# A change to a kernel

A Trainium2 kernel in Tile. Each change is traced through the code before it is run; then its result is given, and at the end why.

## The inputs

From the reference program:

~~~python
D_MODEL = 2048
BATCH = 1
SEQ = 512
DEPTH = 2
N_MIXERS = 2
N_FOX_LAYERS = (DEPTH + 1) // 2
N_RET_LAYERS = DEPTH // 2
FOX_HEAD_DIM = 128
FOX_HEADS = D_MODEL // FOX_HEAD_DIM
FOX_WIDTH = FOX_HEADS * FOX_HEAD_DIM
FOX_BLOCK = 128
FOX_IN_COLS = 4 * FOX_WIDTH + FOX_HEADS
RET_QK_DIM = 256
RET_HEADS = D_MODEL // RET_QK_DIM
RET_V_DIM = 2 * RET_QK_DIM
RET_QK_WIDTH = RET_HEADS * RET_QK_DIM
RET_V_WIDTH = RET_HEADS * RET_V_DIM
RET_CHUNK = 128
RET_IN_COLS = 2 * RET_QK_WIDTH + 2 * RET_V_WIDTH
ROPE_BASE = 10000.0
LN_EPS = 1e-5
GN_EPS = 1e-6
QK_EPS = 1e-6
DEEPNORM_ALPHA = (2.0 * DEPTH) ** 0.25
DEEPNORM_BETA = (8.0 * DEPTH) ** -0.25
kernel_name = "fox_retnet_interleaved_deepnorm"
_drawn_inputs = setup_inputs
def setup_inputs(seed: int = 0) -> dict:
    key = jax.random.key(seed)
    ks = jax.random.split(key, 10)
    std_in = D_MODEL ** -0.5
    fox_col_scale = jnp.ones((FOX_IN_COLS,), jnp.float32).at[2 * FOX_WIDTH:3 * FOX_WIDTH].set(DEEPNORM_BETA)
    ret_col_scale = jnp.ones((RET_IN_COLS,), jnp.float32).at[
        2 * RET_QK_WIDTH:2 * RET_QK_WIDTH + RET_V_WIDTH].set(DEEPNORM_BETA)
    x = jax.random.normal(ks[0], (BATCH, SEQ, D_MODEL), jnp.float32)
    fox_w_in = jax.random.normal(ks[1], (N_FOX_LAYERS, D_MODEL, FOX_IN_COLS), jnp.float32) * std_in * fox_col_scale
    fox_b_f = 3.0 + 0.5 * jax.random.normal(ks[2], (N_FOX_LAYERS, FOX_HEADS), jnp.float32)
    fox_q_gain = 1.0 + 0.02 * jax.random.normal(ks[3], (N_FOX_LAYERS, FOX_HEAD_DIM), jnp.float32)
    fox_k_gain = 1.0 + 0.02 * jax.random.normal(ks[4], (N_FOX_LAYERS, FOX_HEAD_DIM), jnp.float32)
    fox_w_out = (jax.random.normal(ks[5], (N_FOX_LAYERS, FOX_WIDTH, D_MODEL), jnp.float32)
                 * (FOX_WIDTH ** -0.5) * DEEPNORM_BETA)
    ret_w_in = jax.random.normal(ks[6], (N_RET_LAYERS, D_MODEL, RET_IN_COLS), jnp.float32) * std_in * ret_col_scale
    ret_w_out = (jax.random.normal(ks[7], (N_RET_LAYERS, RET_V_WIDTH, D_MODEL), jnp.float32)
                 * (RET_V_WIDTH ** -0.5) * DEEPNORM_BETA)
    ln_gain = 1.0 + 0.02 * jax.random.normal(ks[8], (DEPTH, D_MODEL), jnp.float32)
    ln_bias = 0.02 * jax.random.normal(ks[9], (DEPTH, D_MODEL), jnp.float32)
    return {"x": x, "fox_w_in": fox_w_in, "fox_b_f": fox_b_f, "fox_q_gain": fox_q_gain,
            "fox_k_gain": fox_k_gain, "fox_w_out": fox_w_out, "ret_w_in": ret_w_in,
            "ret_w_out": ret_w_out, "ln_gain": ln_gain, "ln_bias": ln_bias}
def setup_inputs(seed=0):
    import zlib
    import numpy as np
    out = dict(_drawn_inputs(seed))
    spreads = {}
    factors = {'fox_b_f': 55.256, 'fox_q_gain': 31.324, 'fox_k_gain': 87.062}
    for name, (base, spread) in spreads.items():
        noise = np.random.default_rng([zlib.crc32(name.encode()), seed]).standard_normal(out[name].shape)
        drawn = base * np.exp(spread * noise) if base else spread * noise
        out[name] = __import__('jax').numpy.asarray(drawn.astype(out[name].dtype))
    for name, factor in factors.items():
        out[name] = (out[name] * factor).astype(out[name].dtype)
    return out
~~~

## The kernel

This version passes the check below. Parts that the changes do not touch are left out, as marked.

~~~python
from contextlib import ExitStack
from functools import partial
from itertools import zip_longest
import numpy as np
import concourse.bass as bass
import concourse.tile as tile
from concourse import mybir
from concourse.masks import make_identity, make_causal_mask
from concourse._compat import with_exitstack
F32 = mybir.dt.float32
F32R = mybir.dt.float32r
I32 = mybir.dt.int32
AF = mybir.ActivationFunctionType
ALU = mybir.AluOpType
P = 128
D = 2048
S = 512
KT = D // P
ST = S // P
FH = 16
RH = 8
# ... lines 22 to 28 left out
HOME = {"a11": ("f0", "f1"), "s1": ("f2", "f3"), "a12": ("f4", "f5"), "s2": ("f6", "f7"), "s4": ("f8", "f9"),
        "s3": ("f10", "f11"), "a22": ("f12", "f13"), "a21": ("f10", "f11")}
# ... lines 31 to 33 left out
        at = [(c + p.startswith("+"), p.strip("+"), c) for c in range(n) for p in g]
        return [x[1:] for x in sorted(at, key=lambda x: x[0])]
    return [x for g in groups for x in of(g)]
FIRST = (("p2",), ("p1",))
REST = (("p5",), ("p6",), ("p3", "p7"), ("p4",))
ORDER = (("p1", "+p5"), ("p6",), ("p3", "p7"), ("p2", "p4"))
# ... lines 40 to 42 left out
BOTH = [(k, n, c, m) for k in (1, 2) for c in range(2) for n in range(2) for m in range(2)]
# ... lines 44 to 48 left out
SHARES = {"p3": "p7", "p2": "p4"}
# ... lines 50 to 59 left out
class Order:
    def __init__(self):
        self.free = dict(RINGS)
# ... lines 63 to 68 left out
        self.line = []
        self.at = self.loaded = self.added = self.split = 0
    def take(self, ring):
        assert self.free[ring] > 0, ring
        self.free[ring] -= 1
    def give(self, ring, after=0):
        if after:
            self.later.append((self.now + after, ring))
        elif ring == "mmp" and not self.soon(self.due):
            self.emptied.append(self.due)
        else:
            self.free[ring] += 1
# ... lines 81 to 91 left out
    def spawn(self, steps, rank=2):
        task = dict(steps=steps, last=self.now - 1, rank=rank)
        try:
            task["need"] = next(steps)
        except StopIteration:
            return
        at = sum(t["rank"] <= rank for t in self.tasks)
        self.tasks.insert(at, task)
# ... lines 100 to 104 left out
    def each(self, forced, rank):
        went = False
        for task in list(self.tasks):
# ... lines 108 to 110 left out
            if self.now < task["last"] + n.get("wait", 1) or not n.get("until", lambda: True)():
# ... lines 112 to 128 left out
    time = 0.0
    most = LIMIT
    def require(self, met):
        for _ in range(400):
            if met():
                return
            self.time = 2.7
            self.turn()
            self.debt = [max(0.0, d - 2.7) for d in self.debt]
            self.step(True, 1) or self.step(True)
        raise AssertionError("never met")
    def push(self, block):
        block.at = len(self.line)
        self.line.append(block)
        while len(self.line) - self.at > 9:
            self.slot()
# ... lines 145 to 152 left out
    def slot(self):
        i, n = self.at, len(self.line)
        self.turn()
        self.debt = [max(0.0, d - self.time) for d in self.debt]
        self.time = (2.72 if self.line[i].u.wide else 2.88) * self.line[i].part
        if i:
# ... lines 159 to 164 stand in the diff
                self.split_one()
            self.debt[0] += self.line[self.added].add()
            self.added += 1
        while self.split <= min(i + 2, n - 1):
            self.split_one()
        while self.loaded < min(i + 9, n) and all(self.free[r] >= k for r, k in self.line[self.loaded].rings().items()):
            self.line[self.loaded].load()
            self.loaded += 1
        b = self.line[i]
        self.require(b.ready)
        b.multiply()
        self.most = (LIMIT[0], 2.4) if b.p == "p6" and b.last else (2.9, LIMIT[1]) if getattr(b, "turned", False) else LIMIT
        self.step()
        self.at += 1
    def split_one(self):
        b = self.line[self.split]
        if b.before:
            b.before()
        if getattr(b, "parts", 1) == 1:
            self.require(b.ready)
        if b.split():
            self.debt[0] += 1.14
            self.debt[1] += 0.97
        self.split += 1
def need(dve=0.0, act=0.0, pe=0.0, wait=1, until=lambda: True, **rings):
    return dict(dve=dve, act=act, pe=pe, wait=wait, until=until, rings=rings)
@with_exitstack
def trunk(ctx: ExitStack, tc: tile.TileContext, xq, x, fb_f, columns, wf_in, narrow, wide, ln_g, ln_b, rot, decay,
# ... lines 193 to 195 left out
    pool = ctx.enter_context(tc.tile_pool(name="sb", bufs=1))
    psum = ctx.enter_context(tc.tile_pool(name="ps", bufs=1, space=bass.MemoryType.PSUM))
    dram = ctx.enter_context(tc.tile_pool(name="dr", bufs=1, space=bass.MemoryType.DRAM))
    o = Order()
    spawn, take, give, free, require = o.spawn, o.take, o.give, o.free, o.require
# ... lines 201 to 204 left out
    def sb2(name):
        return pool.tile([P, 512], F32, name=name, tag="tmp", bufs=4)
# ... lines 207 to 209 left out
    def raw8(tag):
        return pool.tile([P, 8, 256], F32, name="raw", tag=tag)
    def mmp():
        take("mmp")
        return psum.tile([P, 512], F32, name="mmp", tag="mmp", bufs=2)
# ... lines 215 to 232 left out
        for _ in rsqrt_steps(*args, steps=False):
            pass
    def rsqrt_steps(dst, src, n, scale, eps, aside=None, steps=True):
# ... lines 236 to 254 left out
        for _ in range(3):
# ... lines 256 to 259 left out
    def split(src, h, l):
        nc.scalar.activation(h, src, AF.Copy)
        nc.vector.tensor_sub(l, src, f32(h))
# ... lines 263 to 267 left out
    def new_form(name):
        forms[name] = [pool.tile([P, 8, 256], F32R, name=name, tag=t) for t in home[name]]
        ready[name] = set()
    def split_form(name, src, k0, k1, es=slice(None), whole=True):
        split(src, *(t[:, k0:k1, es] for t in forms[name]))
        if whole:
            ready[name].update(range(k0, k1))
    banks = ["b0", "b1", "b2"]
    stock, whose = ["st0", "st1", "st2"], {}
# ... lines 277 to 283 left out
        yield need(until=lambda: "room" in stock and free["y0"])
# ... lines 285 to 288 left out
    def lend(tag, over):
        yield need(**{tag: 1})
        take(tag)
        stock.append(tag)
        give("st")
        yield need(until=lambda: fox.get(over) and tag in stock and free["st"])
        stock.remove(tag)
        take("st")
        give(tag)
    def in_room(i, shape):
        n = int(np.prod(shape[1:]))
        letters = "abcd"[:len(shape) - 1]
        cut = dict(zip(letters, shape[1:]))
        return room[0][:, i, :n].rearrange(f"p ({' '.join(letters)}) -> p {' '.join(letters)}", **cut)
    def new_raw(shape):
        require(lambda: free["st"])
        take("st")
        tag = stock.pop(0)
        t = in_room(1, shape) if tag == "room" else pool.tile(shape, F32, name="w_raw", tag=tag)
# ... lines 308 to 313 stand in the diff
        def __init__(self, w, n, sink, rows=True, u2="k0", p1="k0"):
            self.w, self.n, self.sink, self.rows, self.u2, self.p1 = w, n, sink, rows, u2, p1
            self.wide = w is wide
# ... lines 317 to 327 stand in the diff
            if self.tags is None:
                x, z, y = banks
                if self.between:
                    x, z = z, x
                if self.early:
# ... lines 333 to 348 stand in the diff
            if self.wide or what == "u2":
                tag = {"p1": self.p1, "p2": "k0", "p5": self.p5}.get(what, self.u2) if self.wide else self.u2
                t = self.kept_tile(tag)
                if self.wide:
# ... lines 353 to 377 left out
        def after(self, p):
# ... lines 379 to 384 left out
                nc.vector.tensor_add(k["p2"][0], k["p2"][0], b["x"])
# ... lines 386 to 398 left out
                nc.vector.tensor_add(k["p1"][0], b["y"], k["p1"][0])
# ... lines 400 to 405 left out
                nc.vector.tensor_sub(k["u2"][0], b["z"], k["u2"][0])
# ... lines 407 to 409 left out
            if p == "p7" and self.early:
                self.sink(1, 1, b["x"], lambda: None, part=1, sign=-1)
                self.sink(1, 0, b["x"], lambda: self.leave("x"), part=0)
            elif p == "p7":
                nc.vector.tensor_sub(k["p5"][0], k["p5"][0], b["x"])
                o.debt[0] += cost
                self.hand(1, 1, "p5")
            if p == "p4" and not self.early:
                self.sink(1, 0, b["x"], lambda after=0: self.leave("x"))
            if p == "p4" and self.early and not self.last:
# ... lines 420 to 430 stand in the diff
            self.leaves, self.last = leaves, last
            order = blocks_of(self.blocks, *order)
            i = order.index(("p3", self.blocks - 1)) if ("p3", 0) in order else 0
            if order[i + 1:i + 3] == [("p7", self.blocks - 1), ("p4", 0)]:
                order[i:i + 2] = order[i + 1], order[i]
            for i, (p, c) in enumerate(order):
                if c == 0 and p in inside:
                    inside[p]()
                shares = i + 1 < len(order) and order[i + 1] == (SHARES.get(p), c)
# ... lines 440 to 450 stand in the diff
        def __init__(self, unit, p, c, e, shares, shared, then_block, then_product, turned=False):
            self.u, self.p, self.c, self.e = unit, p, c, e
            self.shares, self.shared = shares, shared
            self.then_block, self.then_product = then_block, then_product
            self.done = False
            u = unit
            self.chain = p in ("p1", "p5") and c not in u.chain
            if self.chain:
                u.chain[c] = None
# ... lines 460 to 466 stand in the diff
                self.quarter = {"p2": "21", "p3": "22", "p4": "21", "p5": "12", "p6": "22", "p7": "12"}[p]
            if p == "p7" and shared:
                self.quarter = "12"
            assert p != "p7" or shared or turned or self.later
            u.of[p, c] = self
        @property
        def follows(self):
            p = {"p5": "p1", "p6": "p5", "p4": "p6"}.get(self.p)
            return -1 if p is None or self.sums or self.comes or self.again else self.u.of[p, self.c].at
# ... lines 476 to 499 stand in the diff
                u.lent[p, c] = self.t
            if self.later and c >= u.by_dma:
                return 0.0
            elif self.later:
                t = u.lent["p3", c]
                nc.vector.tensor_add(t, t, self.t)
                end_raw(self.t)
            elif p == "p7":
# ... lines 508 to 512 left out
                nc.vector.tensor_add(u.chain[c], u.chain[c], u.lent["p3", c])
# ... lines 514 to 520 left out
        def split(self):
            u, p, c = self.u, self.p, self.c
            if c in u.kept_w and p == "p4":
                self.w = u.kept_w[c]
                return False
            if self.later and u.last:
                for x in ((0,), (), (1,), (2, 3))[c]:
                    u.of["p4", x].split()
                    o.debt[0] += 1.14
                    o.debt[1] += 0.97
            if self.sums:
                raw = u.summed.pop((p, c))
            elif p in ("p1", "p5", "p6", "p4"):
                raw = u.chain[c]
            elif u.once and p in ("p3", "p7"):
                raw = u.lent["p3", c]
            else:
                if self.turned and p == "p3":
                    self.t = u.lent.pop((p, c))
                raw = self.t
            if u.last and p == "p4":
                if c % 2 == 0:
                    u.wide_w = [sb8(f"w_{j}", home["a12" if c == 0 else "s2"][i], F32R)
                                              for i, j in enumerate("hl")]
# ... lines 545 to 556 stand in the diff
                u.add_12(c)
            if u.once and p == "p6":
                u.summed["p4", c] = raw
            if u.early and p == "p6" or u.once and not u.early and p == "p3":
                raw = u.summed["p4", c]
                nc.gpsimd.dma_start(raw.rearrange("p a b -> p (a b)"), u.source("21", c), accum_op=ALU.add)
            return True
# ... lines 564 to 590 left out
    def multiply(u, bank, a, w, c, new, end, es=(0, 1)):
        n = u.shape[1]
        for k in range(n):
            for e in es:
                cut = slice(e * P, (e + 1) * P)
# ... lines 596 to 600 left out
    class Plain:
        def __init__(self, w, n, sink, tags, rows=True, kind="a"):
            self.w, self.n, self.sink, self.rows, self.tags, self.kind = w, n, sink, rows, tags, kind
            self.wide = w is wide
            self.shape = [P, 2, 512] if self.wide else [P, 4, 256]
            self.blocks = 8 // self.shape[1]
            self.left = {(m, n): 2 * self.blocks for m in range(2) for n in range(2)}
            self.bank, self.pair, self.users = {}, {}, {}
        def run(self, order, then={}, before={}, ahead={}, halves={}):
            for i, b in enumerate(order):
                same = last if i and order[i - 1][:3] == b[:3] else None
                last = PlainBlock(self, *b, same, then.get(i), before.get(i), ahead.get(i))
                if i in halves:
                    last.parts, last.halves = 2, halves[i]
                o.push(last)
        def left_half(self):
            return all(self.left[1, n] <= self.blocks for n in range(2))
        def accumulator(self, m, n):
            at = (m, n) if self.wide else m
            if callable(self.tags):
                self.tags = self.tags()
            if self.wide or m not in self.pair:
                tag = self.tags[at]
                require(lambda: free[tag])
                take(tag)
                self.pair[at] = psum.tile([P, 2, 512], F32, name="acc", tag=tag)
                self.users[at] = 1 if self.wide else 2
            t = self.pair[at]
            return t if self.wide else t[:, n].rearrange("p (e n) -> p e n", e=2)
        def leave_after(self, at, after=0):
            self.leave(*at)
        def leave(self, m, n):
            at = (m, n) if self.wide else m
            self.users[at] -= 1
            if self.users[at] == 0:
                give(self.tags[at])
    class PlainBlock:
        def __init__(self, unit, k, n, c, m, same, then, before, ahead, parts=1):
            self.parts = parts
            self.part = 1
            self.u, self.k, self.n, self.c, self.m = unit, k, n, c, m
            self.same, self.then, self.before, self.ahead = same, then, before, ahead
            self.done = False
            self.follows = -1
            self.p = f"b{k}{n}"
        def rings(self):
            return {} if self.same else {"st": 1}
# ... lines 648 to 656 left out
        def pieces(self):
            t, n = self.t.rearrange("p a b -> p (a b)"), 1024 // self.parts
            for i in range(self.parts):
                cut = slice(i * n, i * n + n)
# ... lines 661 to 668 left out
        def split(self):
            if self.same:
                self.w = self.same.w
                return False
            self.w = [pool.tile(self.u.shape, F32R, name=f"w_{j}", tag=f"w_{j}", bufs=3) for j in "hl"]
            if self.parts > 1:
                self.split_both()
            else:
                split(self.t, *self.w)
            end_raw(self.t)
            return True
# ... lines 680 to 689 left out
        def finish(self):
            u, m = self.u, self.m
            if u.wide or all(u.left[m, n] == 0 for n in range(2)):
                for at in ((m, self.n),) if u.wide else ((m, 0), (m, 1)):
                    if u.left[at] == 0 and at in u.bank:
                        u.sink(*at, u.bank.pop(at), partial(u.leave_after, at))
            if self.then:
                self.then()
    aq = {}
    def new_quarters(m):
        for q, t in (("11", home["s4"][0]), ("12", home["s4"][1])) if m == 0 else (("21", "g0"), ("22", "g2")):
            aq[q] = raw8(t)
# ... lines 702 to 708 stand in the diff
                yield need(dve=1.14, act=0.97, until=lambda: (q, c) in there)
                if c == 0:
                    new_form("a" + q)
                split_form("a" + q, cut(q, c), 4 * c, 4 * c + 4)
        yield need(g1=1)
        take("g1")
        t = raw8("g1")
        t = t[:, :4], t[:, 4:]
        for name in ("s1", "s2"):
            for c in range(2):
                yield need(dve=1.14, until=lambda: {("21", c), ("22", c)} <= there)
                if c == 0:
                    new_form(name)
                if name == "s1":
                    nc.vector.tensor_sub(t[c], cut("21", c), cut("22", c))
                else:
                    nc.vector.tensor_sub(t[c], t[c], cut("11", c))
                yield need(dve=1.14, act=0.97)
                split_form(name, t[c], 4 * c, 4 * c + 4)
# ... lines 728 to 735 stand in the diff
            yield need(dve=1.14)
            nc.vector.tensor_sub(cut("21", c), cut("11", c), cut("21", c))
        new_form("s4")
        for c in range(2):
# ... lines 740 to 751 stand in the diff
           for f in (("a11", "a12", "a21", "a22") if i == 0 else FORM.values())} for i in range(3)]
    z_norm = [dram.tile([P, D], F32, name=f"z_norm{s}") for s in range(ST)]
    z_res = {(s, c): dram.tile([P, 512], F32, name=f"z_res{s}{c}") for s in range(ST) for c in range(4)}
    given = [0, 0]
    def give_forms(i, half, m, at, y, ny):
        for f, sign, more in GIVES[half, m]:
            kw = dict(accum_op=ALU.add) if more else {}
# ... lines 759 to 761 left out
        yield need(until=lambda: given[0] >= heads and any(free[t] for t in tags))
# ... lines 763 to 768 left out
        yield need(dve=1.14, act=0.97, wait=4)
# ... lines 770 to 774 left out
        at = {}
# ... lines 776 to 800 left out
        take = lambda *names: lambda: spawn(fetch_forms(i, names))
# ... lines 802 to 816 left out
    def load_x(q, c, parts=1):
        for i in range(parts):
            n = 1024 // parts
            t = aq[q][:, 4 * c:4 * c + 4].rearrange("p a b -> p (a b)")
            nc.sync.dma_start(t[:, i * n:i * n + n], xq[int(q[0]) - 1, int(q[1]) - 1, c, :, i * n:i * n + n])
            yield
    def split_x(q, c, parts=1):
        if c == 0:
            new_form("a" + q)
        for i in range(parts):
            k = 4 * c + 4 // parts * i, 4 * c + 4 // parts * (i + 1)
# ... lines 828 to 833 stand in the diff
        wf = tmp("wf")[:, :KT * FH].rearrange("p (k h) -> p k h", k=KT)
        nc.sync.dma_start(wf, wf_in)
        nc.sync.dma_start(cols, columns)
        nc.sync.dma_start(bf, fb_f.rearrange("a h -> h a"))
        yield need(dve=2.0, act=0.8, wait=4, until=lambda: len(ready.get("a22", ())) == 8 and free["g2"])
# ... lines 839 to 843 left out
        for src, n, at in ((wf, KT, 0), (ws, 8, KT)):
# ... lines 845 to 859 left out
        yield need(act=0.6, tmp=1)
        sums = tmp("sums")[:2 * FH]
        nc.scalar.activation(sums, ps[:2 * FH], AF.Copy)
        nc.vector.tensor_add(fold, ident[:2 * FH, :FH], ident[:2 * FH, FH:2 * FH])
        yield need(pe=0.9)
        nc.tensor.matmul(ps[:FH], fold, sums, start=True, stop=True, skip_group_check=True)
        give("tmp")
        rows = sb8("fg", "g2")[:FH]
        f, a, u, c = (rows[:, i] for i in range(4))
        yield need(act=0.5)
        nc.scalar.activation(f, ps[:FH], AF.Identity, bias=bf)
        give("mmp")
        yield need(act=1.5, dve=0.4, until=lambda: fox.get("wide"))
        nc.scalar.activation(a, f, AF.Abs)
        nc.scalar.activation(a, a, AF.Exp, scale=-1.0)
        nc.vector.tensor_scalar(u, a, 1.0, None, op0=ALU.add)
        yield need(act=0.6, dve=1.2, wait=0)
        nc.scalar.activation(c, u, AF.Ln)
        nc.vector.tensor_scalar(u, u, -1.0, None, op0=ALU.add)
        nc.vector.tensor_sub(a, a, u)
        yield need(dve=2.0, wait=0)
        nc.vector.tensor_add(c, c, a)
        nc.vector.tensor_scalar(f, f, 0.0, None, op0=ALU.min)
        yield need(dve=1.2, wait=0)
        nc.vector.tensor_tensor_scan(u, f, c, 0.0, op0=ALU.add, op1=ALU.subtract)
        fox["rows"] = dram.tile([FH, S], F32, name="c_rows")
        nc.sync.dma_start(fox["rows"], u)
        give("g2", 3)
        fox["forgot"] = True
    class Pair:
        def __init__(self, i):
            self.i = i
            self.raw = None
            self.have = self.stored = self.scored = 0
            self.quick = i >= 6
            self.tags = HOME["s2"] if i == 7 else ("g0", "g1")
            spare = HOME["s1"][0], HOME["s4"][0]
            self.room = {6: (("d0", "g2"), spare), 7: (HOME["a11"], ("d0", "g2"))}.get(i, [("d0", "g2")] * 2)
        def take(self, m, n, tile, done):
            def copy():
                yield need(act=0.5, until=self.has_room)
                if self.raw is None:
                    self.new_raw()
                    self.new_sums()
                nc.scalar.activation(self.raw[m][:, :, n * 256:(n + 1) * 256], tile, AF.Copy)
                yield need(act=1.2)
                self.squares(m, n, tile, 0)
                done()
                self.have += 1
            spawn(copy(), 0)
        def has_room(self):
            return self.raw or fox["emptied"] == self.i and free["in0"] and free["in1"]
        def new_raw(self):
            take("in0")
            take("in1")
            self.raw = [pool.tile([P, 2, 512], F32, name="qk_raw", tag=f"in{i}") for i in range(2)]
# ... lines 916 to 923 left out
        def take_both(self, other, m, n, tile, done):
            def copy():
# ... lines 926 to 932 left out
                to = other.parked[m][:, :, n * 256:(n + 1) * 256]
# ... lines 934 to 959 left out
        def normed(self):
            yield need(until=lambda: self.have == 4 and fox["norms"] == self.i)
            raw = [self.raw[s // 2][:, s % 2] for s in range(ST)]
# ... lines 963 to 983 left out
            def to_parts(t, s):
                parts = [(gain, t[:, i:i + 2], *(p[:, i:i + 2, s * P:(s + 1) * P] for p in self.qk))
# ... lines 986 to 1017 left out
        def head(self, i):
# ... lines 1019 to 1026 left out
            yield need(wait=3, until=lambda: fox["norms"] > self.i and fox["heads"] == head and o.soon(self.due))
# ... lines 1028 to 1123 left out
            for t in range(0 if self.quick else 8):
# ... lines 1125 to 1128 left out
                if products:
# ... lines 1130 to 1132 left out
                    ahead = free["mmp"] and free["tmp"] >= full
# ... lines 1134 to 1151 left out
                if 1 <= t < 4:
                    yield need(wait=wait, tmp=int(not (products and ahead)), **least_cost(t - 1))
# ... lines 1154 to 1190 left out
            if head >= 12:
                yield need(dve=0.8, act=1.2, until=lambda: fox.get("late"), k2=int(head == 12))
                if head == 12:
                    take("k2")
                    fox["kept"] = pool.tile([P, 4, 256], F32, name="y_raw", tag="k2")
# ... lines 1196 to 1226 left out
    pairs = [Pair(i) for i in range(8)]
    qk = {i: Unit(narrow, 1 + j, pairs[i].take) for j, i in enumerate((5, 6))}
    both = {i: Unit(wide, 18 + j, partial(pairs[i].take_both, pairs[i + 1]), u2="k2") for j, i in enumerate((1, 3))}
    vg = [Unit(wide, g, gate_and_value(g), u2="k2") for g in range(4)]
    new_quarters(0)
    new_quarters(1)
    def core(i):
# ... lines 1234 to 1252 stand in the diff
    qk[5].run(then={"p4": partial(core, 5)})
    vg[3].run()
    qk[6].run(then={"p4": partial(core, 6), "p7": lambda: other_homes()})
    def fetch(name, *tags):
# ... lines 1257 to 1263 left out
        home.update(x21=home["s3"], a11=(HOME["s1"][1], HOME["s4"][1]), s1=(HOME["s1"][0], HOME["s4"][0]),
                    s4=HOME["a11"])
# ... lines 1266 to 1280 left out
    def late():
        for name in ("a12", "a22"):
            new_form(name)
        fox["late"] = True
        core(7)
        for name in ("a12", "a22"):
            spawn(fetch_half(name, 0, ("k0", "k1"), False))
        spawn(sums_again(0, "k0", "k1", "in0"))
        spawn(sums_again(4, "k0", "k2", "in1"))
# ... lines 1290 to 1295 left out
        yield need(until=lambda: given[0] >= 12 and (c == 0 or 0 in differences), **{t1: 1, t3: 1})
# ... lines 1297 to 1303 left out
        yield need(dve=1.14, wait=3)
        nc.vector.tensor_sub(d, d, a)
        differences[c] = d
        yield need(dve=1.14, until=lambda: c == 0 or given[0] == FH)
        b = fox["kept"] if c else b
        nc.vector.tensor_sub(a, a, b)
        yield need(dve=1.14, act=0.97, f2=1, f8=1)
# ... lines 1311 to 1314 left out
        yield need(dve=1.14)
        nc.vector.scalar_tensor_tensor(b, b, -1.0, d, op0=ALU.mult, op1=ALU.subtract)
        yield need(dve=1.14, act=0.97, f6=1, f7=1)
# ... lines 1318 to 1321 left out
        yield need(dve=1.14, act=0.97, wait=5, f0=1, f1=1)
# ... lines 1323 to 1336 left out
    Plain(narrow, 3, pairs[7].take, two_banks, kind="x").run(
        BOTH, then={len(BOTH) // 2 - 1: lambda: spawn(fetch("a21", "k2", "k0", "k1")), len(BOTH) - 1: late})
    zt = {}
    st = {}
# ... lines 1341 to 1379 left out
    def add_z(u, scale, src, order, held=3):
        got, steps = loads_of(src, u, order, held) if order else rows_of(src, u)
        def sink(m, n, tile, done, part=None, es=(0, 1), sign=1):
            plus = nc.vector.tensor_add if sign > 0 else nc.vector.tensor_sub
            def add():
# ... lines 1385 to 1391 left out
                for e in es:
                    s = 2 * m + e
                    if part in (0, None):
                        yield need(dve=1.2, wait=once * (1 - e), until=lambda: (m, n, e) in got and o.now - got[m, n, e][1] >= 2)
# ... lines 1396 to 1416 left out
        for _ in range(3):
# ... lines 1418 to 1432 left out
        yield need(dve=2.6, until=lambda: quarters[2 * m] == quarters[2 * m + 1] == 4)
# ... lines 1434 to 1457 left out
        ps, i, last, made = {}, 0, None, []
# ... lines 1459 to 1511 left out
    held = Plain(wide, 4, sink, last_banks)
    held.run(HELD[:24], then={8: lambda s=steps: spawn(s(), 1)})
    def columns_again():
        home.update(a12=home["s2"], s2=home["a12"])
# ... lines 1516 to 1520 left out
        home.update(s3=home["s1"], a21=home["s1"], s1=home["s3"])
        spawn(differences_again())
    sink, steps = add_z(1, ALPHA, x_rows, None)
    apart = Unit(wide, 5, sink)
    add_12 = {c: partial(apart.add_12, c) for c in range(4)}
    apart.run(APART, leaves=True, inside={"p7": lambda: held.run(HELD[24:], then=add_12)},
              then={5: lambda s=steps: spawn(s(), 1), "p2": lambda: give("sums"), "p6": all_but_last,
                    "p3": columns_again, "p4": lambda: spawn(to_columns(1), 1)})
    INNER = [0, 512, 896, 1152]
    class Head:
# ... lines 1531 to 1562 left out
        def attend(self):
# ... lines 1564 to 1571 left out
            yield need(wait=3, until=lambda: self.have == 4 and all(free[t] for t in tags_qk + tags + ("d0",)))
# ... lines 1573 to 1620 left out
            while i < ST or last:
                cost = sum(dve(n(k)) for _, k in last)
                yield need(dve=cost, act=sum(act(n(k)) for x, k in last if x == "split"), pe=1.2, wait=wait,
# ... lines 1624 to 1737 left out
        yield need(tmp=3)
        t, g, b = (tmp(n) for n in ("z_in", "ln_g", "ln_b"))
        nc.sync.dma_start(t, z_norm[s][:, cs])
        for v, src in ((g, ln_g), (b, ln_b)):
            nc.sync.dma_start(v, src[0:1, cs].to_broadcast([P, 512]))
        yield need(dve=0.6, wait=3)
        nc.vector.scalar_tensor_tensor(t, t, ALPHA, g, op0=ALU.mult, op1=ALU.mult)
        give("tmp")
        yield need(dve=0.6)
        nc.vector.scalar_tensor_tensor(t, b, ALPHA, t, op0=ALU.mult, op1=ALU.add)
        nc.gpsimd.dma_start(z_res[s, c], t)
        give("tmp")
        give("tmp", 3)
# ... lines 1751 to 1757 stand in the diff
    for h in heads[1:]:
        if h.h == 2:
            spawn(biases())
        h.qk_unit.run(then={"p3": lambda h=h: spawn(h.attend())})
        then = fetch_while(1) if h.h == RH - 1 else {}
        last = then.get("p4", lambda: None)
        h.vg_unit.run(SLOW if h.h == 1 else ORDER, leaves=h.h == RH - 1,
                      then={**then, "p4": lambda h=h, last=last: (spawn(h.retain()), last())})
    def add_half(u):
        def sink(m, n, tile, done):
            def add():
                for e in range(2):
                    to = z_res[2 * m + e, 2 * u + n]
# ... lines 1771 to 1782 left out
    Unit(wide, 14, add_half(0), u2="in1", p1="y0").run()
    Unit(wide, 15, add_half(1), u2="k2").run(leaves=True, then=fetch_while(2))
# ... lines 1785 to 1788 left out
        for t, src, cs in ((0, ln_g, (0, 1, 2, 3)), (1, ln_b, (0, 1, 2, 3))):
# ... lines 1790 to 1796 left out
        yield need(wait=4)
        nc.gpsimd.dma_start(bf[0:1, :], row_b[0:1, 0:1])
        yield need(wait=4)
# ... lines 1800 to 1803 left out
    def finals(*blocks):
# ... lines 1805 to 1809 left out
        def store(i, c, w, whole=False):
            s = blocks[i]
            z, cs = piece(s, c, w)
            to = out[s * P:(s + 1) * P, cs]
# ... lines 1814 to 1820 left out
    def first_stores():
        yield need(until=lambda: quarters[0] == quarters[1] == 4 and fox.get("biased"))
        centre, store, root = finals(0, 1)
        pieces = [(s, c, 1024) for s in range(2) for c in (0, 2)]
# ... lines 1825 to 1832 left out
        yield need(until=lambda: quarters[2] == 4)
# ... lines 1834 to 1838 left out
        yield need(until=lambda: quarters[3] == 4)
# ... lines 1840 to 1849 left out
    half = lambda s, c: z_res[s, c]
    spawn(join_room(), 0)
    sink, steps = add_z(0, 1, half, "order")
    Unit(wide, 16, sink, u2="k2").run(then={0: lambda s=steps: (spawn(s(), 1), spawn(lend("in1", "half"), 0)),
                                            "p7": lambda: fox.update(half=True)})
    sink, steps = add_z(1, 1, half, "early")
    Unit(wide, 17, sink, u2="k2").run(EARLY, then={0: lambda s=steps: (spawn(s(), 1), spawn(biases_there(), 0)), "p1": lambda: give("sums"), "p5": lambda: spawn(last_gains(), 0),
                                          "p3": lambda: (spawn(first_stores(), 0), spawn(last_stores()))}, last=True)
# ... lines 1858 to 1876 left out
    part = lambda w, at, n: w[:, at:at + n]
    pair = lambda i, n=256: side(part(fin, 256 * i, n), part(fin, D + 256 * i, n))
    narrow = [pair(i) for i in (0, 5, 6, 7)]
    narrow += [side(part(rin, D + 256 * h, 256), part(rin, 256 * h, 256)) for h in range(RH)]
    wide = [side(part(fin, 3 * D + 512 * g, 512), part(fin, 2 * D + 512 * g, 512)) for g in range(4)]
# ... lines 1882 to 1895 left out
    args = [nc.dram_tensor(f"in_{k}", v.shape, F32, kind="ExternalInput").ap() for k, v in arrays.items()]
# ... lines 1897 to 1901 left out
~~~

## The check

Each version is built for the chip and then run in the instruction-level simulator with its race detector on. The run must end, and the outputs must be finite and agree with the reference within bounds. A version can fail by a data race, a semaphore race, a deadlock, NaN or inf, wrong values, a read of memory that it has not written, or a refusal by the build. The simulator fills memory that was never written with NaN and refuses most reads of bytes that still belong to an earlier tile. Tile gives a tile its slot at its first write; tiles of one tag take their slots in the order in which the code first writes them, while other ready work may be reordered; a deadlock over slots is found when the kernel is built.

## Change 1, to the kernel above

~~~diff
--- before.py
+++ after.py
@@ -159,6 +159,8 @@
             self.finish(self.line[i - 1])
         while self.added <= min(i + 3, n - 1):
             while self.loaded <= self.added:
+                while not i and self.free["st"] < self.line[self.loaded].rings().get("st", 0):
+                    self.split_one()
                 self.line[self.loaded].load()
                 self.loaded += 1
             while self.split <= self.line[self.added].follows:
@@ -308,6 +310,8 @@
         whose[id(t)] = tag, t
         return t
     def end_raw(t):
+        if id(t) not in whose:
+            return
         stock.append(whose.pop(id(t))[0])
         give("st")
     class Unit:
@@ -317,11 +321,13 @@
             self.shape = [P, 2, 512] if self.wide else [P, 4, 256]
             self.blocks = 8 // self.shape[1]
             self.tags = None
-            self.early = self.once = self.between = self.adds = False
+            self.early = self.once = self.between = False
+            self.adds, self.chains, self.shared, self.aside = (), None, {}, None
             self.p15_tag = self.p5 = "k1"
             self.bank, self.kept, self.chain, self.lent, self.summed = {}, {}, {}, {}, {}
             self.left = {p: self.blocks for p in FORM}
-            self.kept_w, self.of = {}, {}
+            self.kept_w, self.of, self.apart = {}, {}, {}
+            self.left_to_split = self.blocks
         def source(self, q, c):
             return self.w[self.n, int(q[1]) - 1, int(q[0]) - 1, c]
         def accumulator(self, b):
@@ -333,16 +339,32 @@
                     x, z, y = y, x, z
                 self.tags = dict(x=x, z=z, y=y)
                 banks[:] = z, y, x
-            require(lambda: free[self.tags[b]])
-            take(self.tags[b])
-            t = psum.tile([P, 2, 512], F32, name="acc", tag=self.tags[b])
-            return t if self.wide else t[:, 0].rearrange("p (e n) -> p e n", e=2)
+            tag, half = self.tags[b], 0
+            if isinstance(tag, tuple):
+                tag, half = tag
+            if tag not in self.shared:
+                require(lambda: free[tag])
+                take(tag)
+                t = psum.tile([P, 2, 512], F32, name="acc", tag=tag)
+                if isinstance(self.tags[b], tuple):
+                    self.shared[tag] = t, {0, 1}
+            else:
+                t = self.shared[tag][0]
+            return t if self.wide else t[:, half].rearrange("p (e n) -> p e n", e=2)
         def leave(self, b):
-            give(self.tags[b])
+            tag = self.tags[b]
+            if isinstance(tag, tuple):
+                tag, half = tag
+                self.shared[tag][1].remove(half)
+                if self.shared[tag][1]:
+                    return
+            give(tag)
         def kept_tile(self, tag):
             require(lambda: free[tag])
             take(tag)
             shape = [P, 2, 2, 256]
+            if tag == "tmp":
+                return sb2("kept").rearrange("p (a b n) -> p a b n", a=1, b=2)
             return in_room(0, shape) if tag == "y0" else pool.tile(shape, F32, name="kept", tag=tag)
         def keep(self, what, bank):
             n = self.shape[2]
@@ -420,11 +442,22 @@
                 self.sink(1, 0, b["y"], lambda: self.leave("y"), part=1)
         def add_12(self, c):
             nc.gpsimd.dma_start(self.lent["p3", c].rearrange("p a b -> p (a b)"), self.source("12", c), accum_op=ALU.add)
+        def raw_of(self, q, c):
+            if self.aside is None:
+                return new_raw(self.shape)
+            if c == 0:
+                self.apart[q] = raw8(self.aside[q == "12"])
+            return self.apart[q][:, 4 * c:4 * c + 4]
+        def summed_up(self):
+            return self.left_to_split == 0
         def room_of(self, c):
             if c % 2 == 0:
                 self.two = pool.tile([P, 2, 2, 512], F32, name="v_sum", tag=home["a11" if self.early else "a12"][c // 2])
             return self.two[:, c % 2]
-        def run(self, order=ORDER, then={}, leaves=False, last=False, inside={}):
+        def run(self, *args, **kw):
+            for _ in self.pushes(*args, **kw):
+                pass
+        def pushes(self, order=ORDER, then={}, leaves=False, last=False, inside={}, ahead={}, before={}, halves={}):
             self.early = order is EARLY
             self.once = order is EARLY or order is APART
             self.by_dma = 2 if self.early else 0
@@ -440,11 +473,16 @@
                 shared = i > 0 and order[i - 1] == ({"p7": "p3", "p4": "p2"}.get(p), c)
                 turned = p == "p7" and order[i + 1] == ("p3", c) or p == "p3" and order[i - 1] == ("p7", c)
                 e = (0,) if last and p == "p4" else (0, 1)
-                o.push(Block(self, p, c, e, shares, shared, then.get(i), then.get(p), turned))
+                b = Block(self, p, c, e, shares, shared, then.get(i), then.get(p), turned)
+                b.ahead, b.before, b.halves = ahead.get(i), before.get(i), halves.get(i)
+                b.parts = 2 if b.halves else 1
+                o.push(b)
+                yield
             for c in range(4 if last else 0):
                 o.push(Block(self, "p4", c, (1,), False, False, None, None))
     class Block:
-        before = None
+        before = ahead = halves = None
+        parts = 1
         @property
         def part(self):
             return len(self.e) / 2
@@ -460,7 +498,7 @@
             self.again = e == (1,)
             self.sums = u.once and p == "p4"
             self.later = u.once and p == "p7"
-            self.comes = u.adds and p in ("p5", "p6", "p4")
+            self.comes = p in u.adds
             self.quarter = None
             self.turned = turned
             if not self.sums and not self.comes and not shared and p != "p1" and not (turned and p == "p3"):
@@ -476,24 +514,37 @@
         def rings(self):
             own = self.u.once and self.p in ("p3", "p6")
             own = own or self.later and self.c >= self.u.by_dma
-            return dict(sums=int(self.u.once and self.p == "p6"), q=int(self.chain), st=int(self.quarter is not None and not own) + int(self.turned and self.p == "p7"))
+            chain = {self.chain_tag: int(self.chain)}
+            if self.u.aside and self.p in ("p3", "p7"):
+                return {}
+            return dict(sums=int(self.u.once and self.p == "p6"), **chain, st=int(self.quarter is not None and not own) + int(self.turned and self.p == "p7"))
+        @property
+        def chain_tag(self):
+            return self.u.chains[self.c] if self.u.chains else "q"
         def load(self):
             u = self.u
+            if self.ahead and self.parts == 1:
+                for _ in self.ahead():
+                    pass
             if self.chain:
-                require(lambda: free["q"])
-                take("q")
-                u.chain[self.c] = pool.tile(u.shape, F32, name="w_q", tag="q", bufs=4)
+                tag = self.chain_tag
+                require(lambda: free[tag])
+                take(tag)
+                u.chain[self.c] = pool.tile(u.shape, F32, name="w_q", tag=tag, bufs=4 if tag == "q" else 1)
                 nc.sync.dma_start(u.chain[self.c].rearrange("p a b -> p (a b)"), u.source("11", self.c))
             if self.turned and self.p == "p7":
-                u.lent["p3", self.c] = t = new_raw(u.shape)
+                u.lent["p3", self.c] = t = u.raw_of("22", self.c)
                 nc.sync.dma_start(t.rearrange("p a b -> p (a b)"), u.source("22", self.c))
             if u.once and self.p == "p6":
                 assert free["sums"]
                 u.lent["p3", self.c] = t = u.room_of(self.c)
                 nc.sync.dma_start(t.rearrange("p a b -> p (a b)"), u.source("22", self.c))
             elif self.quarter and not (u.once and self.p == "p3") and not (self.later and self.c >= u.by_dma):
-                self.t = new_raw(u.shape)
-                nc.sync.dma_start(self.t.rearrange("p a b -> p (a b)"), u.source(self.quarter, self.c))
+                self.t = u.raw_of("12", self.c) if self.p == "p7" else u.raw_of("22", self.c) if self.p == "p3" and u.aside else new_raw(u.shape)
+                to, src = self.t.rearrange("p a b -> p (a b)"), u.source(self.quarter, self.c)
+                pieces = [slice(i * 1024 // self.parts, (i + 1) * 1024 // self.parts) for i in range(self.parts)]
+                for cut, _ in zip(pieces, self.ahead() if self.parts > 1 else pieces):
+                    nc.sync.dma_start(to[:, cut], src[:, cut])
         def add(self):
             u, p, c = self.u, self.p, self.c
             if p in ("p2", "p3") and self.shares:
@@ -545,12 +596,18 @@
                 self.w = u.kept_w[c] = [t[:, c % 2 * 2:c % 2 * 2 + 2] for t in u.wide_w]
             else:
                 self.w = [pool.tile(u.shape, F32R, name=f"w_{j}", tag=f"w_{j}", bufs=3) for j in "hl"]
-            split(raw, *self.w)
+            if self.parts > 1:
+                n = u.shape[1] // self.parts
+                for i, _ in enumerate(self.halves()):
+                    split(raw[:, i * n:i * n + n], *(w[:, i * n:i * n + n] for w in self.w))
+            else:
+                split(raw, *self.w)
             if raw is getattr(self, "t", None) and not self.shares:
                 end_raw(raw)
+            u.left_to_split -= p == "p7"
             if p == "p4":
-                give("q")
-            elif u.adds and p in ("p1", "p5", "p6"):
+                give(self.chain_tag)
+            elif {"p1": "p5", "p5": "p6", "p6": "p4"}.get(p) in u.adds:
                 q = {"p1": "12", "p5": "22", "p6": "21"}[p]
                 nc.gpsimd.dma_start(raw.rearrange("p a b -> p (a b)"), u.source(q, c), accum_op=ALU.add)
             if u.early and p == "p3" and c >= u.by_dma:
@@ -702,7 +759,7 @@
             if m:
                 take(t)
     there = set()
-    def combine(rest, plain):
+    def combine(rest, plain, first=None):
         cut = lambda q, c: aq[q][:, 4 * c:4 * c + 4]
         for q in ("21", "22") if rest else ():
             for c in range(2):
@@ -728,8 +785,6 @@
             if name == "s1":
                 if rest:
                     split_room()
-                else:
-                    give("g2")
         for c in range(2):
             yield need(dve=1.14)
             nc.vector.tensor_add(t[c], t[c], cut("12", c))
@@ -740,12 +795,20 @@
             yield need(dve=1.14, act=0.97)
             split_form("s4", t[c], 4 * c, 4 * c + 4)
         give("g1")
-        yield need(until=plain.left_half)
+        if rest:
+            yield need(until=plain.left_half)
         new_form("s3")
         for c in range(2):
             yield need(dve=1.14, act=0.97)
             split_form("s3", cut("21", c), 4 * c, 4 * c + 4)
         give("g0")
+        if not rest:
+            for c in range(2):
+                yield need(dve=1.14, act=0.97, until=first)
+                if c == 0:
+                    new_form("a22")
+                split_form("a22", cut("22", c), 4 * c, 4 * c + 4)
+            give("g2")
     values = [dram.tile([P, ST, 512], F32, name=f"values{g}") for g in range(4)]
     gates = [dram.tile([P, ST, 512], F32, name=f"gates{g}") for g in range(4)]
     yf = [{f: dram.tile([P, 8, 256] if i == 0 else [P, 2, 8, P], F32, name=f"y_{f}{i}")
@@ -828,6 +891,12 @@
             split_form("a" + q, aq[q][:, k[0]:k[1]], *k)
             yield
         there.add((q, c))
+    def arrive(c):
+        for q in ("21", "22"):
+            for _ in load_x(q, c):
+                pass
+        yield need(wait=5)
+        there.update({("21", c), ("22", c)})
     fox = dict(heads=0, norms=0, emptied=0)
     def forget():
         yield need(tmp=2)
@@ -1234,19 +1303,28 @@
         spawn(pairs[i].normed())
         for j in range(2):
             spawn(pairs[i].head(j))
-    first = Plain(narrow, 0, pairs[0].take, lambda: banks[:2])
-    spawn(combine(False, first), 1)
-    ahead, before, halves = {}, {}, {}
-    for i, (k, n, c, m) in enumerate(BOTH):
-        if n == 0:
-            part = f"{m + 1}{k}", c, 2 if i < 2 else 1
-            ahead[i] = partial(load_x, *part)
-            if i:
-                before[i] = lambda part=part: [None for _ in split_x(*part)]
-            else:
-                halves[i] = partial(split_x, *part)
-    first.run(BOTH, halves=halves, then={len(BOTH) - 1: lambda: (spawn(forget()), core(0))}, before=before, ahead=ahead)
-    vg[0].run(FIRST + REST, then={"p1": lambda: spawn(lend("k0", "wide")), "p7": lambda: fox.update(wide=True)})
+    first = Unit(narrow, 0, pairs[0].take, u2="tmp")
+    first.adds, first.chains = ("p5", "p6", "p4"), ("in0", "in1")
+    first.aside = HOME["a22"]
+    a, b, c = banks
+    first.tags, vg[0].tags = dict(x=(a, 0), z=(a, 1), y=c), dict(x=b, y=b, z=c)
+    vg[0].adds, vg[0].p5, vg[0].u2 = first.adds, "k2", "k0"
+    spawn(combine(False, None, first.summed_up), 1)
+    def all_of(*parts):
+        return lambda: [None for p in parts for _ in p()]
+    rows = lambda q, c, n=1: dict(ahead=partial(load_x, q, c, n), before=partial(split_x, q, c, n))
+    x12, x11 = [rows("12", 0, 2), rows("12", 1)], [rows("11", 0), rows("11", 1)]
+    columns_of = vg[0].pushes(
+        FIRST + REST, ahead={0: x12[0]["ahead"], 2: x12[1]["ahead"]}, halves={0: x12[0]["before"]},
+        before={2: all_of(x12[1]["before"])}, then={"p7": lambda: fox.update(wide=True)})
+    heads_of = first.pushes(
+        (("p1",), ("p2",)) + REST, ahead={i: x["ahead"] for i, x in enumerate(x11)},
+        before={i: all_of(x["before"]) for i, x in enumerate(x11)},
+        then={0: lambda: spawn(arrive(0), 0), 1: lambda: spawn(arrive(1), 0), "p4": lambda: (spawn(forget()), core(0))})
+    for n, m in ((4, 4), (4, 2), (4, 2), (4, 6), (12, 0)):
+        for of, k in ((columns_of, n), (heads_of, m)):
+            for _ in range(k):
+                next(of)
     for i in (1, 3):
         both[i].run(then={"p4": lambda i=i: (core(i), spawn(pairs[i + 1].fetch()), core(i + 1))})
         vg[(i + 1) // 2].run()
@@ -1751,7 +1829,8 @@
     heads = [Head(h) for h in range(RH)]
     first = heads[0]
     first.qk_unit.run(EACH[0], then={0: lambda: spawn(combine(True, first.qk_unit), 1)})
-    first.vg_unit.between = first.vg_unit.adds = True
+    first.vg_unit.between = True
+    first.vg_unit.adds = "p5", "p6", "p4"
     first.vg_unit.run(FIRST)
     first.qk_unit.run(EACH[1], then={len(EACH[1]) - 1: lambda: spawn(first.attend())})
     first.vg_unit.run(REST, then={"p4": lambda: spawn(first.retain())})
~~~

### Trace

1. Hunks in order.
 - `slot`: at `i == 0`, `split_one()` runs while ring `st` lacks a slot.
 - `end_raw`: returns for tiles not in `whose`.
 - `Unit.__init__`: `adds` becomes a tuple; `chains`, `shared`, `aside`, `apart`, `left_to_split` are new.
 - `accumulator`/`leave`: a tag may be `(tag, half)`, so two accumulators share one PSUM tile `[P,2,512]`.
 - `kept_tile`: tag `tmp` gives a `[P,1,2,256]` view.
 - `raw_of`, `summed_up`, and `run` split into `run` and the generator `pushes`, with `ahead`, `before`, `halves`.
 - `Block`: `comes`, `rings`, `chain_tag`, `load`, and `split` in two parts.
 - `combine`: `a22` is made last, with `g2` given after it.
 - `arrive`: loads quarters 21 and 22.
 - Driver: `first` becomes a `Unit` on `in0`, `in1`, `f12`, `f13`, interleaved with `vg[0]`; `lend("k0", ...)` goes away.
 - `first.vg_unit.adds` is now the tuple.

2. Do the counts close? `vg[0]` is wide, so it has 8/2 = 4 blocks and 7*4 = 28 pushes; the list takes 4+4+4+4+12 = 28. `first` has 8/4 = 2 blocks, 14 pushes; the list takes 4+2+2+6 = 14. Neither generator needs another `next`, since the loop after it is `range(0)`. Line order: vg p2; heads p1, p2; vg p1; heads p5; vg p5; heads p6; vg p6; heads p3, p7, p7, p3, p4, p4; vg p3/p7, p4.

3. First trip of `slot`, i = 0. Blocks 0 to 3 are vg p2, each wanting one `st`; the stock is `st0` to `st2`. Blocks 0, 1, 2 load and are added. For block 3 `free["st"]` is 0 < 1, so `split_one()` splits block 0, already loaded and added; `end_raw(raw)` returns its slot. No spin occurs.

4. Block 0 has `parts = 2`. In `load`, `zip(pieces, self.ahead())` emits one `load_x` DMA for rows of 12, then half of the weight, twice: columns 0:1024/2 and the rest. `split` enumerates `halves()`: `split_x` splits two k rows, yields, and the weight half `raw[:, i:i+1]` is split, since n = 2//2 = 1. The third `next` adds `("12", 0)` to `there` and ends. All 1024 columns and both halves are written before multiply. `ready` is skipped in `split_one` because `parts` is 2, and is checked later by `self.require(b.ready)`.

5. Block 2 has `ahead` and `parts == 1`, so the 12 rows for c = 1 are loaded in `load` and split in `before`, ahead of `require(b.ready)`. Heads p1 does the same with 11, c = 0 and 1. Every `aq` read has its loader earlier in the code.

6. Chains: `first.chains = ("in0", "in1")`. p1 takes the tag, loads quarter 11, and after its split an accumulating DMA adds 12; after p5 it adds 22; after p6 it adds 21. Is the set tested with the right name? `{"p1": "p5", "p5": "p6", "p6": "p4"}.get(p) in u.adds` fires for p1, p5 and p6 exactly, while p4 gives `chain_tag`. For other products `.get` is None, and `None in ()` or in the tuple is False. Each accumulate touches a tile that the previous split read and the next split reads; Tile tracks these tile accesses. `first.vg_unit` gets the same sequence it had.

7. The pair's sink waits for `free["in0"] and free["in1"]`, which are held by the chains until the p4 splits. Could a result hold a bank that a later product needs? Splits run two blocks ahead, so both p4 splits are done by the slot of p3 c = 1. Which accumulator holds the first result, and when x is left, lies in the omitted part of `after`. The printed lines show x left by p4 once.

8. Shared PSUM tile: x is half 0 and z half 1 of tag `a`. Each half is 512 fp32, one 2 KiB bank. By the Trainium skill's PSUM page, `first_mm` clears only the bank of its output, so starting a group in z does not clear x's bits. `leave` removes a half and gives the tag only when both are gone. If a half were left and taken again, `remove` would raise KeyError; the lines that would decide this are omitted, so it stays open.

9. `vg[0].tags` has x and y both on `b`, and z on `c`, which is also `first`'s y. Each taking goes through `require(lambda: free[tag])`. y must be evacuated to `k0` before p1 takes x; four head blocks run between. `banks` is not rotated for these two units and the tags are given back, so later units find all three.

10. `aside`: quarter 22 goes to `f12`, quarter 12 to `f13`. Order: p3 c0 allocates `apart["22"]`, p7 c0 allocates `apart["12"]`, turned p7 c1 loads 22 and 12 slices at 4:8, turned p3 c1 loads nothing. Every `c == 0` comes before its `c == 1`. `rings()` returns {} for them, matching the absence of `new_raw`. `end_raw` on these slices finds no id in `whose`, and `whose` keeps its tiles alive, so no id is reused.

11. `a22` also lives in `f12`, `f13`. `left_to_split` falls on p7's split only. For the last block p7 c1 is split before p3 c1, so `summed_up()` can be true with the p3 c1 split, which reads `f12`, still to be emitted. A step between those slots may write `a22` first in code order. Does this lock? The new tile's first write waits for the old tile's release, which waits for the p3 split. That split needs `raw` and a `w_h`/`w_l` slot, freed by the matmuls of a block three earlier. Those are p3 or p7 blocks or earlier, using other forms: 22's form serves p4, which comes later in the line. The split itself does not need `a22`, and other ready work may be moved ahead of a waiting write. No cycle is closed, though the margin is thin.

12. `combine(False, ...)`: 21 and 22 arrive by `arrive(c)`, spawned at heads p1; `there` gates them. `s4` takes `f8`, `f9`, the homes of quarters 11 and 12, after `t + 12` and `11 - 21` for both c. `a22` reads `cut("22", c)` in `g2` before `give("g2")`. `forget` waits for 8 rows of `a22` and `free["g2"]`, so `fg` comes after.

13. Kept tiles: `first.u2 = "tmp"` gives 512 columns as 1*2*256, fitting a narrow accumulator `[P,2,256]`. `vg[0]` uses `k0` for p1, p2, u2, and `k2` for p5; without `lend` `k0` is free. No SBUF tag grows: `in0`, `in1`, `f12` already hold tiles of at least that size.

14. Weighing: counts, loads, chains and forms close. Two places remain open: re-use of a shared half, on omitted lines, and the `f12` handover of step 11. The riskiest new access is the p3 c1 read of `f12` near the first `a22` write; it is closed by tile release after all accessors and by p3's split not needing `a22`. The forecast is a pass, with a build-time lock or refusal as the main risk.

Verdict before the run: it passes the check (chance of passing: 62 in 100).

### Result

The version deadlocked.

~~~text
DeadlockException: Deadlock detected!
Tile w_raw_915 (needed by I-916, InstDMACopy from kernel.py::547) is waiting for a slot of tag 'st0' of pool 'sb' (bufs=1); all of that tag's slots are held by w_raw_744.
Tile a22_813 (needed by I-815, InstActivation from kernel.py::263) is waiting for a slot of tag 'f12' of pool 'sb' (bufs=1); all of that tag's slots are held by raw_596.
If the tiles on a line above must be live at the same time, raise bufs= for their tag or give some of them another tag.
  line 1977, in kernel: with tile.TileContext(nc) as tc:
~~~

## Trying a fix

`a22_813` waits for `f12`, held by `raw_596`, the quarter 22 tile of `raw_of`. `w_raw_915`, waiting for `st0` behind `w_raw_744`, belongs to a later weight load. Step 11 saw the order but dismissed the lock. The splits run p3 c0, p7 c0, p7 c1, p3 c1, and `left_to_split` starts at 2 and falls only on p7. It is 0 after p7 c1, so `combine` writes `a22` in code before p3 c1's split reads `raw_596`. The slot's release needs that read, which likely stands behind the waiting activation; later splits, and so the release of `w_raw_744`, then stand still too. The new gate set this off. It must count every split that reads `f12` or `f13`: 2 p3 and 2 p7. Counting both holds with or without the swap.

~~~diff
--- before.py
+++ after.py
@@ -328,5 +328,5 @@
             self.left = {p: self.blocks for p in FORM}
             self.kept_w, self.of, self.apart = {}, {}, {}
-            self.left_to_split = self.blocks
+            self.left_to_split = 2 * self.blocks
         def source(self, q, c):
             return self.w[self.n, int(q[1]) - 1, int(q[0]) - 1, c]
@@ -605,5 +605,5 @@
             if raw is getattr(self, "t", None) and not self.shares:
                 end_raw(raw)
-            u.left_to_split -= p == "p7"
+            u.left_to_split -= p in ("p3", "p7")
             if p == "p4":
                 give(self.chain_tag)
~~~

The counter starts at 4 and reaches 0 only with p3 c1's split, so all readers of both raw tiles precede `a22` in code. The first p4 block is split one slot later, and its `require(b.ready)` can drive `combine`, of rank 1, to make the form. No space is added. The risks are tighter timing of `a22` and a second fault in the shared bank or the `in0`, `in1` handover; a pass is likelier than not. Chance of passing: 77 in 100.

The patched version passed the check.

The pass confirms that gating `a22` on all four p3 and p7 splits cures the fault for the check; the patched version was not run on a chip. It does not show which instruction held up p3 c1's split: that link was called likely and stays inferred. That every reader of the two raw tiles precedes `a22` also rests on the parts of `Block.add` that are left out. The patch gives up the start of the `a22` split between p7 c1 and p3 c1. The shared bank and both chain tags stay as the change has them.

## Why change 1 failed

The rule that decides the case is about the order in which the code emits accesses: where an engine keeps the written order, as under `tc.manual_schedule()`, the next tile of a slot must not be written in code before a reader, on the same engine, of the tile that holds it, since the later reader then stands behind the waiting write. It comes from the kernel's code and the build message. Before the change `first` was a `Plain` without `aside`, so none of its weight quarters lay in `f12`.

On a chip. The build stops while the instructions are being ordered, so no program exists and nothing reaches a chip.

The trace in hindsight. Step 11 went wrong. It saw that "`summed_up()` can be true with the p3 c1 split, which reads `f12`, still to be emitted", then closed with "other ready work may be moved ahead of a waiting write". That was taken as a guarantee. The trace did not ask which engine both instructions use: `split` starts with `nc.scalar.activation` for the form and for the weight alike, so the waiting write and one of the two reads that must free its slot both run on ScalarE; the other, `tensor_sub`, runs on VectorE.

Step 14 repeated the mistake by calling the handover "closed by tile release after all accessors": that release is the very thing waited for.

The counts in step 2, the splitting at the start in step 3 and the load order in step 10 hold on a recount. The re-use of a shared half, left open in step 8, raised no error in the run that passed.

To carry over. When a counter gates the reuse of a pool slot, list every block that reads the old tile in the order actually pushed, swaps included, and check that the counter reaches zero only after the last of them is emitted. A reader of the old tile emitted after the new tile's first write, on the same engine and where that engine keeps the written order, is a reason to forecast deadlock, not a thin margin.
